# A change to a kernel

A Trainium2 kernel in raw Bass. Each change is traced through the code before it is run; then its result is given, and at the end why.

## The inputs

From the reference program:

~~~python
D_MODEL = 1024
BATCH = 1
SEQ = 1024
DEPTH = 1
GRID_W = 64
CTX_LEN = 256
RET_HEADS = 4
RET_DV = D_MODEL // (2 * RET_HEADS)
RET_DK = RET_DV // 2
HG_HEADS = 4
HG_DV = D_MODEL // (2 * HG_HEADS)
HG_DK = HG_DV
RET_QK_W = RET_HEADS * RET_DK
RET_V_W = RET_HEADS * RET_DV
HG_K_W = HG_HEADS * HG_DK
HG_V_W = HG_HEADS * HG_DV
PROJ_WIDTHS = (RET_QK_W, RET_QK_W, RET_V_W, RET_V_W, HG_K_W, HG_K_W, HG_K_W, HG_V_W, HG_V_W)
PROJ_W = sum(PROJ_WIDTHS)
CHUNK = 64
ROPE_BASE = 10000.0
EPS = 1e-6
N_EXPERTS = 32
TOP_K = 4
D_FF = D_MODEL
SWIGLU_LIMIT = 7.0
SWIGLU_ALPHA = 1.702
MOE_BLOCK = 128
kernel_name = "hybrid_retention_hgrn2_moe_dit"
_drawn_inputs = setup_inputs
def setup_inputs(seed: int = 0) -> dict:
    key = jax.random.key(seed)
    ks = jax.random.split(key, 20)
    f32 = jnp.float32
    sd = D_MODEL ** -0.5
    nrm = lambda k, s: jax.random.normal(k, s, f32)
    return {
        "x": nrm(ks[0], (BATCH, SEQ, D_MODEL)),
        "c": nrm(ks[1], (BATCH, D_MODEL)),
        "ctx": nrm(ks[2], (BATCH, CTX_LEN, D_MODEL)),
        "c_ctx": nrm(ks[3], (D_MODEL,)),
        "w_ada": nrm(ks[4], (DEPTH, D_MODEL, 6 * D_MODEL)) * sd,
        "b_ada": nrm(ks[5], (DEPTH, 6 * D_MODEL)) * 0.02,
        "norm_mix_w": 1.0 + 0.02 * nrm(ks[6], (DEPTH, D_MODEL)),
        "norm_ffn_w": 1.0 + 0.02 * nrm(ks[7], (DEPTH, D_MODEL)),
        "w_in": nrm(ks[8], (DEPTH, D_MODEL, PROJ_W)) * sd,
        "w_out": nrm(ks[9], (DEPTH, D_MODEL, D_MODEL)) * sd,
        "hg_lb": nrm(ks[10], (DEPTH + 1, 2, HG_K_W)) * 0.5,
        "hg_norm_w": 1.0 + 0.02 * nrm(ks[11], (DEPTH, HG_DV)),
        "router_w": nrm(ks[12], (DEPTH, D_MODEL, N_EXPERTS)) * sd,
        "router_b": nrm(ks[13], (DEPTH, N_EXPERTS)) * 0.01,
        "w1": nrm(ks[14], (DEPTH, N_EXPERTS, D_MODEL, 2 * D_FF)) * sd,
        "b1": nrm(ks[15], (DEPTH, N_EXPERTS, 2 * D_FF)) * 0.02,
        "w2": nrm(ks[16], (DEPTH, N_EXPERTS, D_FF, D_MODEL)) * (D_FF ** -0.5),
        "b2": nrm(ks[17], (DEPTH, N_EXPERTS, D_MODEL)) * 0.02,
        "norm_final_w": 1.0 + 0.02 * nrm(ks[18], (D_MODEL,)),
    }
def setup_inputs(seed=0):
    import zlib
    import numpy as np
    out = dict(_drawn_inputs(seed))
    spreads = {}
    factors = {'hg_lb': 2.714,
     'hg_norm_w': 2.982,
     'router_b': 2.855,
     'b1': 6.587,
     'b2': 8.0,
     'norm_final_w': 2.874}
    for name, (base, spread) in spreads.items():
        noise = np.random.default_rng([zlib.crc32(name.encode()), seed]).standard_normal(out[name].shape)
        drawn = base * np.exp(spread * noise) if base else spread * noise
        out[name] = jnp.asarray(drawn.astype(out[name].dtype))
    for name, factor in factors.items():
        out[name] = (out[name] * factor).astype(out[name].dtype)
    return out
~~~

## The kernel

This version passes the check below. Parts that the changes do not touch are left out, as marked.

~~~python
from contextlib import ExitStack
import numpy as np
import concourse.bass as bass
from concourse import mybir
F32 = mybir.dt.float32
F32R = mybir.dt.float32r
U32 = mybir.dt.uint32
I32 = mybir.dt.int32
ALU = mybir.AluOpType
ACT = mybir.ActivationFunctionType
AX = mybir.AxisListType
P = 128
D = 1024
KT = D // P
CTX, SEQ = 256, 1024
CT, LT = CTX // P, SEQ // P
# ... lines 17 to 19 left out
RDK = 64
HALF = RDK // 2
ADA = 6 * D
NE = 32
TOPK = 4
EPS = 1e-6
CAP = 256
LIMIT = 7.0
PARTS = SEQ // CAP
UNITS = NE + TOPK * SEQ // CAP
# ... lines 30 to 35 stand in the diff
def constants():
    p = np.arange(P)
    f = np.float32
    out = {"ident": np.eye(P, dtype=f)}
# ... lines 40 to 50 left out
    col = np.stack([np.stack([gf[i] ** (p + 1), gb[i] ** (P - p), RDK ** -0.5 * gf[i] ** (P - 1 - p), RDK ** -0.5 * gb[i] ** p,
# ... lines 52 to 67 left out
def alone(engine, passed):
    engine.sem_inc(passed, 1)
class Steps:
    def __init__(self, engine, sem, base=0):
        self.engine, self.sem, self.base, self.n = engine, sem, base, 0
    def did(self, ins):
        self.n += 1
        ins.then_inc(self.sem, 1)
        return self.n
    def wait(self, n=None):
        self.engine.wait_ge(self.sem, self.base + (self.n if n is None else n))
    def link(self, ins):
        self.did(ins)
# ... lines 81 to 87 stand in the diff
        at = -(-self.nc.sbuf_base // 32) * 32
        x = self.sb(name, shape)
        return x, self.nc.alloc_sbuf_tensor_at(name + "_r", shape, F32R, offset=at)
# ... lines 91 to 107 stand in the diff
        cols = t.sb("cols", [P, 48])
        sc = t.sb("sc", [P, 2, KT])
        scs = t.sb("scs", [P, 2, KT])
        square = t.sb("square", [P, D])
# ... lines 112 to 121 left out
        x_in = [t.sem(f"x_in{i}") for i in range(NT)]
        c_in = t.sem("c_in")
        acc_in = t.sem("acc_in")
        zeroed = t.sem("zeroed")
        squared = t.sem("squared")
        ms_ready = t.sem("ms_ready")
        root_ready = t.sem("root_ready")
        normed = t.sem("normed")
        turned = t.sem("turned")
        evacuated = t.sem("evacuated")
        cols_turned = t.sem("cols_turned")
        cols_ready = t.sem("cols_ready")
        silu_part = t.sem("silu_part")
        s_ready = t.sem("s_ready")
        ada_cols = t.sem("ada_cols")
        dve = t.sem("mod_dve")
        row_summed = t.sem("row_summed")
        row_ready = t.sem("row_ready")
        row_out = t.sem("row_out")
        lb_part = t.sem("lb_part")
        slots, landed, released = keep["slots"], keep["landed"], keep["released"]
        uT, lb, oml = keep["uT"], keep["lb"], keep["oml"]
# ... lines 144 to 150 stand in the diff
            sp.dma_start(dram["lists"], dram["empty_lists"]).then_inc(keep["emptied"], 16)
            sp.dma_start(dram["sum"][SEQ:, :], dram["spare_rows"]).then_inc(keep["emptied"], 16)
            sp.dma_start(ident[:], dram["ident"]).then_inc(keep["const_in"], 16)
            sp.dma_start(rows[0:16, :], dram["b_ada"][0, 0:2 * D].rearrange("(r p) -> r p", p=P)).then_inc(c_in, 16)
            sp.dma_start(rows[16:24, :], dram["norm_mix_w"][0].rearrange("(r p) -> r p", p=P)).then_inc(c_in, 16)
            sp.dma_start(rows[24:40, :], dram["hg_lb"].rearrange("a b (r p) -> (a b r) p", p=P)).then_inc(c_in, 16)
            sp.dma_start(sc[:, 0, :], dram["c"][0].rearrange("(p k) -> p k", k=KT)).then_inc(c_in, 16)
            sp.dma_start(sc[:, 1, :], dram["c_ctx"].rearrange("(p k) -> p k", k=KT)).then_inc(c_in, 16)
            sp.wait_ge(zeroed, 1)
            sp.dma_start(acc[0:1, :], dram["b_ada"][0:1, 2 * D:]).then_inc(acc_in, 16)
# ... lines 161 to 173 left out
        def _(act):
            act.wait_ge(c_in, 80)
            act.activation(scs[:], sc[:], ACT.Sigmoid).then_inc(silu_part, 1)
            act.wait_ge(cols_ready, 1)
            act.wait_ge(lb_part, 1)
            act.activation(lb[:], lbd[:], ACT.Sigmoid).then_inc(keep["lb_ready"], 1)
            for i in range(NT):
                act.wait_ge(x_in[i], 16)
                if i:
                    act.wait_ge(squared, i)
                act.activation(square[:], xt[:, i, :], ACT.Square, accum_out=ms[:, i:i + 1]).then_inc(squared, 1)
            act.wait_ge(ms_ready, 1)
            act.activation(rstd[:], ms[:], ACT.Sqrt).then_inc(root_ready, 1)
            for i in range(NT):
                for b in range(2):
                    n = 2 * i + b
                    act.wait_ge(turned, n + 1)
                    act.activation(uT[:, 4 * b:4 * b + 4, i * P:(i + 1) * P], tp[n % 4][:].rearrange("p (k t) -> p k t", k=4), ACT.Copy).then_inc(evacuated, 1)
            for j in range(8):
                act.wait_ge(row_summed, j + 1)
                act.activation(arow[:, j * 512:(j + 1) * 512], pr[j % 2][0:1, :], ACT.Copy).then_inc(row_ready, 1)
        @block.vector
        def _(v):
# ... lines 197 to 224 left out
            bias = cols[:, 0:16]
# ... lines 226 to 234 left out
        def _(pe):
# ... lines 236 to 262 left out
            pe.wait_ge(zeroed, 2)
            for j in range(8):
                n = PLAN.index((2 if j >= 4 else 1, KT - 1))
                pe.wait_ge(released[n % SLOTS], n // SLOTS + 1)
# ... lines 267 to 269 left out
def project(pe, out, uT, tile, w, cols):
    for k in range(KT):
        mm = pe.matmul(out, uT[:, k, tile * P:(tile + 1) * P], w[:, k, cols], start=(k == 0), stop=(k == KT - 1))
# ... lines 273 to 279 stand in the diff
        NM = len(FINE) + 1
# ... lines 281 to 300 left out
        stage = [t.sb(f"h_stage{i}", [P, 256]) for i in range(2)]
# ... lines 302 to 313 left out
        S = {x: t.sem("h_" + x) for x in names}
        slots, landed, released = keep["slots"], keep["landed"], keep["released"]
        staged = [t.sem(f"h_staged{i}") for i in range(2)]
# ... lines 317 to 324 left out
        STATES_AT = 1 + 3 * NL + 2 * (LT + 1)
# ... lines 326 to 332 stand in the diff
            for i in range(SLOTS):
                sp.wait_ge(released[i], b0)
            sp.dma_start(masks[:].rearrange("p a b -> p (a b)"), dram["masks"]).then_inc(S["const_in"], 16)
            sp.dma_start(scan[:], dram["scanmask"]).then_inc(S["const_in"], 16)
            sp.dma_start(nw[:], dram["hg_norm_w"].to_broadcast((P, P))).then_inc(S["const_in"], 16)
            with sp.Fori(0, HEADS) as h:
                at = [sp.snap(h * P + x) for x in (O_ZF, O_ZB, O_HQ, O_HV, O_HG)]
# ... lines 340 to 343 left out
                sp.dma_start(W[0][:, :, 0:P], win[:, :, bass.ds(at[0], P)]).then_inc(landed[0], 16)
                sp.dma_start(W[0][:, :, P:], win[:, :, bass.ds(at[1], P)]).then_inc(landed[0], 16)
                sp.wait_ge(S["v_done"], h * 3)
                alone(sp, S["s_passed"])
                sp.dma_start(W[1][:, :, 0:P], win[:, :, bass.ds(at[2], P)]).then_inc(landed[1], 16)
                sp.dma_start(W[1][:, :, P:], win[:, :, bass.ds(at[3], P)]).then_inc(landed[1], 16)
# ... lines 350 to 366 left out
        def _(pe):
# ... lines 368 to 479 left out
        def _(act):
            with act.Fori(0, HEADS) as h:
# ... lines 482 to 534 left out
                def take(n):
                    act.wait_ge(S["task_done"], h * TASKS + (n + 1))
                    act.wait_ge(staged[n % 2], h * (8 * TASKS) + 16 * (n // 2))
                    act.activation(stage[n % 2][:], pj[n % 2][:, 0:256], ACT.Copy).then_inc(S["task_taken"], 1)
# ... lines 539 to 552 left out
                alone(act, S["a_passed"])
# ... lines 554 to 559 stand in the diff
                g.wait_ge(S["u_done"], h * 6)
                g.tensor_tensor(c3(kdec[0]), c3(cum[0])[:, :, P - 1:P].to_broadcast((P, NT, P)), c3(cum[0]), ALU.subtract).then_inc(S["pool_sub"], 1)
                g.wait_ge(S["cumulated"], h * 2 + 2)
                g.tensor_tensor(cum[1][:], cumb[:], cum[1][:], ALU.subtract).then_inc(S["pool_sub"], 1)
                g.wait_ge(S["pool_sub"], h * 3 + 2)
                g.tensor_tensor(c3(qdec[1], 0, SEQ), c3(cumb, CTX)[:, :, P - 1:P].to_broadcast((P, LT, P)), c3(cum[1], CTX), ALU.subtract).then_inc(S["pool_sub"], 1)
                for half in range(2):
                    g.wait_ge(S["s_done"], h * LT + half * HT)
                    for l, hl in enumerate(LEVELS):
                        nb = HN // (2 * hl)
                        view = lambda x: x.rearrange("p (b f n) -> p b f n", f=2, n=hl)
                        fwd, bwd = (view(cum[d][:, CTX + half * HN:CTX + (half + 1) * HN]) for d in range(2))
                        k4, q4 = view(wk[:, l, :]), view(wq[:, l, :])
                        mf = fwd[:, :, 0, hl - 1:hl].to_broadcast((P, nb, hl))
                        mb = bwd[:, :, 1, 0:1].to_broadcast((P, nb, hl))
                        for out, x, y in ((k4[:, :, 0], mf, fwd[:, :, 0]), (k4[:, :, 1], bwd[:, :, 1], mb),
                                          (q4[:, :, 0], mb, bwd[:, :, 0]), (q4[:, :, 1], fwd[:, :, 1], mf)):
                            g.tensor_tensor(out, x, y, ALU.subtract).then_inc(S["lev_sub"], 1)
        @block.vector
        def _(v):
# ... lines 580 to 585 left out
            with v.Fori(0, HEADS) as h:
# ... lines 587 to 641 left out
                def pick(j):
                    v.wait_ge(S["s_done"], h * LT + (j + 1))
                    c.did(v.tensor_tensor(picked[:, 0:4, :], ps[2 * (j % 2)][:].rearrange("p (r n) -> p r n", r=4), masks[:, 0:4, :], ALU.mult))
                    c.link(v.tensor_tensor(picked[:, 4:NM, :], ps[2 * (j % 2) + 1][:, 0:(NM - 4) * P].rearrange("p (r n) -> p r n", n=P), masks[:, 4:NM, :], ALU.mult))
                    if j >= 2:
                        v.wait_ge(S["o_done"], h * LT + (j - 1))
                    v.tensor_reduce(st[j % 2][:], picked[:].rearrange("p r n -> p n r"), AX.X, ALU.add).then_inc(S["st_ready"], 1)
                    v.wait_ge(S["st_ready"], h * LT + (j + 1))
                    assert c.n == PICKED[j], (c.n, j)
# ... lines 651 to 666 left out
                for j in range(HT + 1, LT):
                    pick(j)
                finish(1)
# ... lines 670 to 676 stand in the diff
        sig = t.sb("r_sig", [P, HEADS, LT, P])
# ... lines 678 to 698 left out
        u_done states_ready s_done st_ready o_done squared root_ready o_ready""".split()
        S = {x: t.sem("r_" + x) for x in names}
# ... lines 701 to 707 stand in the diff
            def load(h):
                if h >= VQK:
                    sp.wait_ge(S["o_done"], 2 * (h - VQK + 1))
                    sp.wait_ge(S["kd_ready"], h - VQK + 1)
                sp.dma_start(vqk[h % VQK][:], dram["projected"][h * TASKS:h * TASKS + NT, :, :].rearrange("n p c -> p n c")).then_inc(vqk_in[h % VQK], 16)
            load(0)
            sp.dma_start(cos[:].rearrange("p a b -> p (a b)"), dram["cos"]).then_inc(S["trig_in"], 16)
            sp.dma_start(sin[:].rearrange("p a b -> p (a b)"), dram["sin"]).then_inc(S["trig_in"], 16)
            sp.dma_start(dcol[:], dram["retcols"]).then_inc(S["decay_in"], 16)
            sp.dma_start(decay[:], dram["retdecay"]).then_inc(S["decay_in"], 16)
            for h in range(1, VQK):
                load(h)
            for h in range(HEADS):
                sp.dma_start(raw_gate[:, h].rearrange("p (n i) c -> p n (i c)", i=2), dram["projected"][h * TASKS + NT:(h + 1) * TASKS, :, :].rearrange("n p c -> p n c")).then_inc(S["gate_in"], 16)
            sp.dma_start(keep["hg_o"][:], dram["merged"].rearrange("(i p) n -> p i n", p=P)[:, :, HEADS * P:]).then_inc(keep["hg_in"], 16)
            for j in range(SLOTS):
                sp.dma_start(keep["slots"][j][:].rearrange("p (k n) -> p k n", k=2), dram["w_out"][0].rearrange("(k p) n -> p k n", p=P)[:, 2 * j:2 * j + 2, :]).then_inc(keep["w_out_in"][j], 16)
            for h in range(VQK, HEADS):
                load(h)
        @block.tensor
        def _(pe):
# ... lines 729 to 776 left out
            for h in range(HEADS):
# ... lines 778 to 783 left out
                outputs(h)
# ... lines 785 to 790 stand in the diff
                act.wait_ge(S["rotated"], h + 1)
# ... lines 792 to 844 left out
        def _(v):
# ... lines 846 to 908 left out
                gate(h)
# ... lines 910 to 916 stand in the diff
        fw = t.sb("o_fw", [P, D])
        rw = t.sb("o_rw", [P, KT, NE])
        rb = t.sb("o_rb", [P, NE])
        earlier = t.sb("o_earlier", [P, P])
        tokens = t.sb("o_tokens", [P, LT])
# ... lines 922 to 928 stand in the diff
        h_ = [t.sb(f"o_h{j}", [P, D]) for j in range(2)]
        sq = t.sb("o_sq", [P, D])
# ... lines 931 to 936 left out
        top = t.sb("o_top", [P, LT, 8])
# ... lines 938 to 943 left out
        pick = t.sb("o_pick", [P, LT, TOPK, NE])
# ... lines 945 to 950 left out
        more = t.sb("o_more", [NE, 3, PARTS])
# ... lines 952 to 955 left out
        py = [t.ps(f"o_py{j}", [P, 2, 512]) for j in range(2)]
# ... lines 957 to 969 stand in the diff
        def _(sp):
            def load(i):
                if i >= XS:
                    sp.wait_ge(S["h_ready"], i - XS + 1)
                sp.dma_start(x[i % XS][:], dram["x"][0][i * P:(i + 1) * P, :]).then_inc(x_in[i % XS], 16)
            for n, dst in enumerate((g1, shift, scale)):
                sp.dma_start(dst[:], dram["ada_rows"][:, n * D:(n + 1) * D].to_broadcast((P, D))).then_inc(S["const_in"], 16)
            sp.dma_start(fw[:], dram["norm_ffn_w"].to_broadcast((P, D))).then_inc(S["const_in"], 16)
# ... lines 978 to 980 left out
            sp.dma_start(rb[:], dram["router_b"].to_broadcast((P, NE))).then_inc(S["const_in"], 16)
            sp.dma_start(tokens[:], dram["tokens"]).then_inc(S["const_in"], 16)
            sp.dma_start(experts[:], dram["experts"]).then_inc(S["const_in"], 16)
            sp.dma_start(iota[:], dram["unit_ids"]).then_inc(S["const_in"], 16)
# ... lines 985 to 990 stand in the diff
                if i + XS < LT:
# ... lines 992 to 997 stand in the diff
        @block.tensor
        def _(pe):
# ... lines 1000 to 1066 left out
        def _(act):
# ... lines 1068 to 1081 left out
            def turned_rows(i):
                for n in range(2):
                    act.wait_ge(S["v_turned"], 2 * i + n + 1)
                    act.wait_ge(S["logits_done"], i)
                    act.activation(vT[:, 4 * n:4 * n + 4, :], tb[n][:].rearrange("p (k n) -> p k n", k=4), ACT.Copy).then_inc(S["vT_ready"], 1)
            act.wait_ge(S["set"], 3)
            for j in range(SLOTS):
                act.wait_ge(keep["w_out_in"][j], 16)
                act.activation(whi[j][:], raw[j][:], ACT.Copy).then_inc(S["whi_made"], 1)
                if j == 0:
                    high_rows(0)
            for i in range(LT):
                if i:
                    root(i - 1)
                if i + 1 < LT:
# ... lines 1097 to 1108 stand in the diff
            def low_rows(i):
                for n in range(2):
                    v.wait_ge(S["mhi_ready"], 2 * i + n + 1)
                    at = (slice(None), slice(4 * n, 4 * n + 4), slice(None))
                    v.tensor_tensor(mlo[i % 2][at], tb[n][:].rearrange("p (k n) -> p k n", k=4), mhi[i % 2][at].bitcast(F32), ALU.subtract).then_inc(S["mlo_ready"], 1)
            def residual(i):
                h = h_[i % 2]
                v.wait_ge(S["y_done"], i + 1)
# ... lines 1117 to 1130 left out
            def choose(i):
# ... lines 1132 to 1139 left out
                shape = (P, TOPK, NE)
# ... lines 1141 to 1143 left out
                v.wait_ge(S["seen_ready"], i + 1)
                v.tensor_tensor(seen[:, i + 1, :], seen[:, i, :], sel[:, i, :], ALU.add).then_inc(S["seen_ready"], 1)
            def targets(i):
# ... lines 1147 to 1151 left out
                v.tensor_copy(desti[:, four], dest[:, four]).then_inc(S["dest_ready"], 1)
                v.wait_ge(S["exped"], i + 1)
                c.link(v.tensor_reduce(den[:, i:i + 1], ex[:, i, :], AX.X, ALU.add))
                c.link(v.reciprocal(den[:, i:i + 1], den[:, i:i + 1]))
                v.tensor_scalar(pairs[:, i, :, 1], ex[:, i, :], den[:, i:i + 1], None, ALU.mult).then_inc(S["pairs_ready"], 1)
            v.memset(ones[:], 1.0).then_inc(S["set"], 1)
# ... lines 1158 to 1163 stand in the diff
                if j == 0:
                    low_rows(0)
            v.wait_ge(S["const_in"], 16 * NCONST)
            c.did(v.tensor_scalar(base[:], experts[:], float(SEQ), None, ALU.mult))
            c.did(v.tensor_copy(pairs[:, :, :, 0], tokens[:].unsqueeze(2).to_broadcast((P, LT, TOPK))))
            c.link(v.scalar_tensor_tensor(scale[:], scale[:], 1.0, fw[:], ALU.add, ALU.mult))
            for i in range(LT):
# ... lines 1171 to 1175 left out
                    low_rows(i + 1)
                if i:
# ... lines 1178 to 1183 stand in the diff
            targets(LT - 2)
            choose(LT - 1)
            targets(LT - 1)
            ids = iota[:, UNITS:UNITS + 1]
            begin, begin_all = iota[:, UNITS + 1:UNITS + 1 + PARTS], iota[:, UNITS + 1 + PARTS:]
            v.wait_ge(S["counted"], 1)
# ... lines 1190 to 1195 stand in the diff
            c.link(v.tensor_copy(cnt[:, 1:2], pl[0:NE, 0:1]))
            c.link(v.tensor_tensor(more[:, 2, :], cnt[:, 1:2].to_broadcast((NE, PARTS)), iota[:, 0:PARTS], ALU.add))
# ... lines 1198 to 1200 left out
            c.link(v.tensor_reduce(keep["own"][0:NE], mine[:].rearrange("e j u -> e u j"), AX.X, ALU.add))
            c.did(v.tensor_scalar(units[:, 0, :], keep["own"][0:NE], ids, None, ALU.mult))
# ... lines 1203 to 1208 left out
            v.sem_inc(S["unit_step"], 1)
            for at in range(NE, P, NE):
                c.did(v.tensor_copy(keep["own"][at:at + NE], keep["own"][0:NE]))
            v.wait_ge(S["counted"], 3)
            v.tensor_copy(keep["units"][:], pl[0:1, 0:4 * UNITS]).then_inc(S["units_done"], 1)
# ... lines 1214 to 1222 stand in the diff
                    g.wait_ge(S["dest_ready"], n // TOPK + 1)
                    g.wait_ge(S["pairs_ready"], n // TOPK + 1)
# ... lines 1225 to 1267 stand in the diff
        def expert_of(e, u):
            return e.value_load(U[0:1, bass.ds(u, 1)], min_val=0, max_val=NE - 1)
        def count_of(e, u):
            return e.value_load(U[0:1, bass.ds(u + UNITS, 1)], min_val=0, max_val=SEQ)
        def groups_of(nb):
# ... lines 1273 to 1275 left out
            rows = [first + 2 * nb + r for r in range(2)]
            return step, act, rows
# ... lines 1278 to 1319 stand in the diff
            def gather(b):
                g.indirect_dma_start(xg[b][:], None, dram["v_rows"], bass.IndirectOffsetOnAxis(ap=idx_next[:, b:b + 1], axis=0),
                                     bounds_check=SEQ - 1, oob_is_err=False).then_inc(gath[b], 16)
# ... lines 1323 to 1330 stand in the diff
                load_lists(u + 1)
                g.wait_ge(S["next_ready"], u + 2)
# ... lines 1333 to 1339 left out
                g.wait_ge(S["scattered"], u * (16 * NB))
                g.wait_ge(S["y_taken"], u * 2 + 2)
                g.wait_ge(S["now_ready"], u + 1)
# ... lines 1343 to 1354 left out
            g.wait_ge(S["scattered"], n_units * (16 * NB))
# ... lines 1356 to 1362 left out
        def _(pe):
            n_units = units_of(pe)
            def turn(src, at, bank):
                for k in range(4):
                    tt = pe.transpose(tb[bank][:, k * P:(k + 1) * P], src[:, (4 * at + k) * P:(4 * at + k + 1) * P], ident[:])
                return tt
# ... lines 1369 to 1375 stand in the diff
                def body(nb):
# ... lines 1377 to 1392 left out
                    def products(i, b):
                        out = acc[ACC_OF[i // 2]]
                        if i % 2 == 0:
                            col = (i // 2 % 2) * D + (i // 4) * 512
# ... lines 1397 to 1408 left out
                    def first_two():
# ... lines 1410 to 1416 left out
                        for i in range(2):
                            products(i, 1).then_inc(S["piece_done"], 1)
                    def down(i, between=None):
                        pe.wait_ge(S["wlo_made"], u * PIECES + (i + 1))
                        for j in range(2):
                            out = acc[Y_ACC[j]]
                            for b in range(nb):
                                if i == 8:
                                    pe.matmul(out[:, b, :], pick2[:], bias[:, j * 512:(j + 1) * 512], start=True, stop=False)
                                for k in range(2):
                                    w = slice(k * D + j * 512, k * D + (j + 1) * 512)
                                    kk = 2 * (i - 8) + k
                                    mm = three(out[:, b, :], ahi, alo, kk, slice(b * P, (b + 1) * P), whi[i % RING][:, w], wlo[i][:, w], kk == KT - 1)
# ... lines 1430 to 1436 stand in the diff
                            turn_rows(1, r, r)
# ... lines 1438 to 1459 left out
                    down(11)
# ... lines 1461 to 1483 stand in the diff
                def body(nb):
                    step, act_group, row_group = groups_of(nb)
                    def part(to, k4, b, g):
# ... lines 1487 to 1515 left out
                    high(14, u)
# ... lines 1517 to 1531 stand in the diff
                v.tensor_tensor(wlo[i % PIECES][:], raw[i % PIECES][:], whi[i % RING][:].bitcast(F32), ALU.subtract).then_inc(S["wlo_made"], 1)
            def next_index(loads):
                v.wait_ge(S["lists_in"], loads)
                v.tensor_copy(idx_next[:], lists[:, :, 0]).then_inc(S["next_ready"], 1)
            def low_part(to, hi, k4, b, g, count, step):
                v.wait_ge(S["hi_made"], count)
                at = (slice(None), slice(4 * k4, 4 * k4 + 4), slice(b * P, (b + 1) * P))
                v.tensor_tensor(to[at], tb[g % 2][:].rearrange("p (k n) -> p k n", k=4), hi[at].bitcast(F32), ALU.subtract).then_inc(S["lo_made"], step)
# ... lines 1540 to 1553 stand in the diff
                v.wait_ge(S["next_ready"], u + 1)
                v.wait_ge(S["now_ready"], u)
                v.wait_ge(S["y_taken"], u * 2)
                v.tensor_copy(gate_mid[:], lists[:, :, 1]).then_inc(S["gates_ready"], 1)
                v.tensor_copy(idx_mid[:], idx_next[:]).then_inc(S["mid_ready"], 1)
                def body(nb):
# ... lines 1560 to 1562 left out
                    def gated(hf):
                        v.wait_ge(S["piece_done"], u * PIECES + (4 * hf + 2))
                        v.tensor_scalar(glu[:, 0:nb], acc[ACC_OF[2 * hf]][:, 0:nb], LIMIT, None, ALU.min).then_inc(S["glu_ready"], 1)
                    def linear(hf):
                        l_ = lin[hf][:, 0:nb]
                        n = u * 2 + (hf + 1)
                        v.wait_ge(S["piece_done"], u * PIECES + (4 * hf + 4))
# ... lines 1570 to 1604 left out
                    v.wait_ge(S["piece_done"], u * PIECES + 9)
# ... lines 1606 to 1610 left out
                    v.wait_ge(S["scattered"], u * (16 * NB))
                    v.wait_ge(S["mid_ready"], u + 1)
                    v.tensor_copy(idx_now[:], idx_mid[:]).then_inc(S["now_ready"], 1)
                    v.wait_ge(S["gates_ready"], u + 1)
                    rest(14, u)
                    v.wait_ge(S["piece_done"], u * PIECES + PIECES)
                    take(0)
                    take(1)
# ... lines 1619 to 1632 stand in the diff
            for i in range(LT):
                sp.dma_start(x[:, i, :], dram["sum"][i * P:(i + 1) * P, :]).then_inc(x_in[i], 16)
            sp.dma_start(nw[:], dram["norm_final_w"].rearrange("(a n) -> a n", a=1).to_broadcast((P, D))).then_inc(w_in, 16)
            for i in range(LT):
                sp.wait_ge(ready, i + 1)
                sp.dma_start(dram["out"][0, i * P:(i + 1) * P, :], x[:, i, :]).then_inc(out, 16)
            sp.wait_ge(out, 16 * LT)
        @block.scalar
        def _(act):
            for i in range(LT):
                act.wait_ge(x_in[i], 16)
                if i:
                    act.wait_ge(squared, i)
                act.activation(sq[:], x[:, i, :], ACT.Square, accum_out=ms[:, i:i + 1]).then_inc(squared, 1)
            for i in range(LT):
                act.wait_ge(ms_ready, i + 1)
                act.activation(ms[:, i:i + 1], ms[:, i:i + 1], ACT.Sqrt).then_inc(root_ready, 1)
        @block.vector
        def _(v):
            v.wait_ge(w_in, 16)
            for i in range(LT):
                r = ms[:, i:i + 1]
                v.wait_ge(squared, i + 1)
                v.tensor_scalar(r, r, 1.0 / D, EPS, ALU.mult, ALU.add).then_inc(ms_ready, 1)
            for i in range(LT):
                r = ms[:, i:i + 1]
                v.wait_ge(root_ready, i + 1)
                v.reciprocal(r, r).then_inc(inv_ready, 1)
                v.wait_ge(inv_ready, i + 1)
                v.scalar_tensor_tensor(x[:, i, :], x[:, i, :], r, nw[:], ALU.mult, ALU.mult).then_inc(ready, 1)
IN = ["x", "c", "ctx", "c_ctx", "w_ada", "b_ada", "norm_mix_w", "norm_ffn_w", "w_in", "w_out", "hg_lb",
      "hg_norm_w", "router_w", "router_b", "w1", "b1", "w2", "b2", "norm_final_w"]
def build(nc, dram, stages=99):
    with ExitStack() as ctx:
# ... lines 1667 to 1669 left out
        dram["sum"] = nc.dram_tensor("sum", [SEQ + CAP, D], F32, kind="Internal").ap()
        dram["lists"] = nc.dram_tensor("lists", [NE * SEQ, 2], F32, kind="Internal").ap()
        dram["projected"] = nc.dram_tensor("projected", [HEADS * TASKS, P, 256], F32, kind="Internal").ap()
# ... lines 1673 to 1682 stand in the diff
            modulate(nc, m, dram, keep)
# ... lines 1684 to 1686 left out
        keep["own"] = m.sb("own", [P, UNITS])
        with ExitStack() as mix:
            t = Machine(nc, mix)
            keep["ret_o"] = t.sb("ret_o", [P, HEADS, LT, P])
# ... lines 1691 to 1696 stand in the diff
            experts(nc, m, dram, keep)
# ... lines 1698 to 1702 left out
    arrays, dram = {}, {}
# ... lines 1704 to 1712 left out
~~~

## The check

Each version is built for the chip and then run in the instruction-level simulator with its race detector on. The run must end, and the outputs must be finite and agree with the reference within bounds. A version can fail by a data race, a semaphore race, a deadlock, NaN or inf, wrong values, a read of memory that it has not written, or a refusal by the build. The simulator fills memory that was never written with NaN and refuses most reads of bytes that still belong to an earlier tile.

## Change 1, to the kernel above

~~~diff
--- before.py
+++ after.py
@@ -30,6 +30,8 @@
 SLOTS = 4
 WSLOT = 2048
 TASKS = NT + LT // 2
+PIECES, RING = 12, 4
+SBUF_TOP = 229344
 LEVELS = [64, 32, 16, 8, 4, 2, 1]
 FINE = LEVELS[2:]
 O_RQ, O_RK, O_RV, O_RG, O_HQ, O_ZF, O_ZB, O_HV, O_HG = 0, 256, 512, 1024, 1536, 2048, 2560, 3072, 3584
@@ -81,7 +83,7 @@
         self.wait()
 class Machine:
     def __init__(self, nc, ctx):
-        self.nc, self.ctx, self.sems = nc, ctx, []
+        self.nc, self.ctx, self.sem_ctx, self.sems = nc, ctx, ctx, []
     def sb(self, name, shape, dt=F32):
         return self.ctx.enter_context(self.nc.sbuf_tensor(name, shape, dt))
     def sb_twice(self, name, shape):
@@ -91,17 +93,20 @@
     def ps(self, name, shape=(P, 512), dt=F32):
         return self.ctx.enter_context(self.nc.psum_tensor(name, list(shape), dt))
     def sem(self, name):
-        self.sems.append(self.ctx.enter_context(self.nc.semaphore(name)))
+        self.sems.append(self.sem_ctx.enter_context(self.nc.semaphore(name)))
         return self.sems[-1]
-    def clear(self):
-        with self.nc.Block() as block:
-            @block.gpsimd
-            def _(g):
-                for x in self.sems:
-                    g.sem_clear(x)
+    def stage(self, keep):
+        self.sem_ctx, self.sems, self.stale = ExitStack(), [], keep["stale"].sems
+        old = keep["stale"]
+        keep["stale"] = self
+        self.ctx.callback(old.sem_ctx.close)
+        return self
+    def clear_stale(self, g):
+        for x in self.stale:
+            g.sem_clear(x)
 def modulate(nc, m, dram, keep):
     with ExitStack() as ctx:
-        t = Machine(nc, ctx)
+        t = Machine(nc, ctx).stage(keep)
         xt = t.sb("xt", [P, NT, D])
         acc = t.sb("acc", [P, 4 * D])
         rows = t.sb("rows", [48, P])
@@ -144,7 +149,6 @@
         ident = keep["ident"]
         others = [(g, k) for g in (1, 2) for k in range(KT)]
         PLAN = [(0, n // 3) if n % 3 == 0 else others[n - n // 3 - 1] for n in range(3 * KT)]
-        ctx.callback(t.clear)
         block = ctx.enter_context(nc.Block())
         @block.sync
         def _(sp):
@@ -273,7 +277,7 @@
     return mm
 def hgrn2(nc, m, dram, keep):
     with ExitStack() as ctx:
-        t = Machine(nc, ctx)
+        t = Machine(nc, ctx).stage(keep)
         HT = LT // 2
         HN = HT * P
         NL = len(LEVELS)
@@ -326,7 +330,6 @@
         PICKED = [STATES_AT + 2 * (j + 1) for j in range(HT)]
         PICKED += [PICKED[-1] + 3 * NL + 2] + [PICKED[-1] + 3 * NL + 3 + 2 * (j + 1) for j in range(HT - 1)]
         STEPS = PICKED[-1] + 1
-        ctx.callback(t.clear)
         block = ctx.enter_context(nc.Block())
         @block.sync
         def _(sp):
@@ -554,6 +557,7 @@
                 act.dma_start(dram["merged"].rearrange("(i p) n -> p i n", p=P)[:, :, bass.ds(at_o, P)], o[:]).then_inc(S["o_out"], 16)
         @block.gpsimd
         def _(g):
+            t.clear_stale(g)
             with g.Fori(0, HEADS) as h:
                 c3 = lambda x, a=0, z=N: x[:, a:z].rearrange("p (i n) -> p i n", n=P)
                 g.wait_ge(S["cumulated"], h * 2 + 1)
@@ -670,7 +674,7 @@
                 assert c.n == STEPS, c.n
 def retention(nc, m, dram, keep):
     with ExitStack() as ctx:
-        t = Machine(nc, ctx)
+        t = Machine(nc, ctx).stage(keep)
         VQK = 3
         vqk = [t.sb(f"r_vqk{i}", [P, NT, 256]) for i in range(VQK)]
         raw_gate = t.sb("r_raw_gate", [P, HEADS, LT, P])
@@ -701,7 +705,6 @@
         vqk_in = [t.sem(f"r_vqk_in{i}") for i in range(VQK)]
         o = keep["ret_o"]
         ident = keep["ident"]
-        ctx.callback(t.clear)
         block = ctx.enter_context(nc.Block())
         @block.sync
         def _(sp):
@@ -785,6 +788,12 @@
                 if not last:
                     scores(h + 1, 0)
                     updates(h + 1)
+        @block.gpsimd
+        def _(g):
+            t.clear_stale(g)
+        @block.gpsimd
+        def _(g):
+            t.clear_stale(g)
         @block.scalar
         def _(act):
             def decayed(h):
@@ -910,7 +919,7 @@
             finish(HEADS - 1)
 def route(nc, m, dram, keep):
     with ExitStack() as ctx:
-        t = Machine(nc, ctx)
+        t = Machine(nc, ctx).stage(keep)
         XS = 4
         g1 = t.sb("o_g1", [P, D])
         scale, shift = t.sb("o_scale", [P, D]), t.sb("o_shift", [P, D])
@@ -922,7 +931,6 @@
         experts = t.sb("o_experts", [P, NE])
         base = t.sb("o_base", [P, NE])
         ones = t.sb("o_ones", [P, P])
-        whi = [t.sb(f"o_whi{j}", [P, WSLOT], F32R) for j in range(SLOTS)]
         x = [t.sb(f"o_x{j}", [P, D]) for j in range(XS)]
         mhi = [t.sb(f"o_mhi{j}", [P, KT, P], F32R) for j in range(2)]
         mlo = [t.sb(f"o_mlo{j}", [P, KT, P], F32R) for j in range(2)]
@@ -957,13 +965,15 @@
         pl, pp = t.ps("o_pl"), t.ps("o_pp")
         names = """rw_in late_in const_in dve set whi_made wlo_made m_turned mhi_ready mlo_ready y_done h_ready squared root_ready v_ready
         v_turned vT_ready logits_done lg_ready top_ready exped sel_ready placed_done pairs_ready
-        dest_ready scattered seen_ready counted unit_step units_done""".split()
+        dest_ready scattered seen_ready counted unit_step units_done
+        zeroed bias_in bias_high bias_ready first_high""".split()
         S = {n: t.sem("o_" + n) for n in names}
         v_out, sum_out = ([t.sem(f"o_{n}{j}") for j in range(2)] for n in ("v_out", "sum_out"))
         x_in = [t.sem(f"o_x_in{j}") for j in range(XS)]
         ident = keep["ident"]
-        raw, wlo = keep["slots"], keep["slots_r"]
-        ctx.callback(t.clear)
+        raw, wlo, whi = keep["slots"], keep["slots_r"], keep["whi"]
+        yo, bias = keep["yo"], keep["bias"]
+        assert nc.sbuf_base <= keep["top"]
         block = ctx.enter_context(nc.Block())
         NCONST = 8
         @block.sync
@@ -985,6 +995,10 @@
             sp.dma_start(earlier[:], dram["earlier"]).then_inc(S["late_in"], 16)
             for i in range(2, XS):
                 load(i)
+            sp.wait_ge(S["zeroed"], 1)
+            for i in range(2):
+                sp.dma_start(yo[i * NE:(i + 1) * NE].rearrange("p b n -> p (b n)"), dram["b1"][0]).then_inc(S["bias_in"], 16)
+                sp.dma_start(yo[(i + 2) * NE:(i + 3) * NE, 0, :], dram["b2"][0]).then_inc(S["bias_in"], 16)
             for i in range(LT):
                 sp.wait_ge(S["h_ready"], i + 1)
                 sp.dma_start(dram["sum"][i * P:(i + 1) * P, :], h_[i % 2][:]).then_inc(sum_out[i % 2], 16)
@@ -992,6 +1006,9 @@
                     load(i + XS)
                 sp.wait_ge(S["v_ready"], i + 1)
                 sp.dma_start(dram["v_rows"][i * P:(i + 1) * P, :], vv[i % 2][:]).then_inc(v_out[i % 2], 16)
+            sp.wait_ge(S["y_done"], LT)
+            for i in range(SLOTS):
+                load_piece(sp, dram, keep, raw[i], i, slice(0, 1))
             for j in range(2):
                 sp.wait_ge(v_out[j], 16 * LT // 2)
                 sp.wait_ge(sum_out[j], 16 * LT // 2)
@@ -1097,12 +1114,20 @@
                     high_rows(i + 1)
                 if i >= 2:
                     exponents(i - 2)
+                if i == 2:
+                    act.wait_ge(S["bias_in"], 16 * 4)
+                    act.activation(bias[:], yo[:].rearrange("p b n -> p (b n)"), ACT.Copy).then_inc(S["bias_high"], 1)
                 if i:
                     turned_rows(i - 1)
             root(LT - 1)
             exponents(LT - 2)
             turned_rows(LT - 1)
             exponents(LT - 1)
+            act.wait_ge(S["y_done"], LT)
+            for i in range(RING - 1):
+                act.wait_ge(keep["w_in"][i], 16)
+                act.activation(whi[i][:], raw[i][:], ACT.Copy).then_inc(S["first_high"], 1)
+            act.wait_ge(S["first_high"], RING - 1)
         @block.vector
         def _(v):
             c = Steps(v, S["dve"])
@@ -1158,6 +1183,7 @@
             v.memset(seen[:, 0, :], 0.0).then_inc(S["seen_ready"], 1)
             v.memset(den[:], 0.0).then_inc(S["set"], 1)
             v.memset(eps[:], EPS).then_inc(S["set"], 1)
+            v.memset(yo[:], 0.0).then_inc(S["zeroed"], 1)
             for j in range(SLOTS):
                 v.wait_ge(S["whi_made"], j + 1)
                 v.tensor_tensor(wlo[j][:], raw[j][:], whi[j][:].bitcast(F32), ALU.subtract).then_inc(S["wlo_made"], 1)
@@ -1178,6 +1204,14 @@
                     normed(i - 1)
                 if i >= 2:
                     targets(i - 2)
+                if i == 2:
+                    v.wait_ge(S["bias_high"], 1)
+                if i in (2, 3):
+                    rows = slice((2 * i - 3) * NE, (2 * i - 2) * NE)
+                    v.tensor_tensor(bias[rows], yo[rows].rearrange("p b n -> p (b n)"), bias[rows].bitcast(F32), ALU.subtract).then_inc(S["bias_ready"], 1)
+                if i == 4:
+                    for one_hot in keep["pick"]:
+                        c.did(v.memset(one_hot[:].bitcast(F32), 0.0))
             residual(LT - 1)
             choose(LT - 2)
             normed(LT - 1)
@@ -1190,6 +1224,7 @@
             c.link(v.tensor_copy(cnt[:, 0:1], pl[0:NE, 0:1]))
             c.link(v.tensor_tensor(more[:, 1, :], cnt[:, 0:1].to_broadcast((NE, PARTS)), begin, ALU.subtract))
             c.link(v.tensor_scalar(more[:, 0, :], more[:, 1, :], 0.0, None, ALU.is_gt))
+            c.link(v.memset(more[0:1, 0, 0:1], 1.0))
             v.tensor_reduce(n_parts[:], more[:, 0, :], AX.X, ALU.add).then_inc(S["unit_step"], 1)
             v.wait_ge(S["unit_step"], 1)
             v.wait_ge(S["counted"], 2)
@@ -1214,9 +1249,11 @@
             v.wait_ge(S["units_done"], 1)
             v.tensor_scalar(keep["units"][:, 2 * UNITS + 1:2 * UNITS + 2], pl[0:1, 2 * UNITS:2 * UNITS + 1], -1.0, None, ALU.add).then_inc(S["units_done"], 1)
             v.wait_ge(S["units_done"], 2)
+            v.wait_ge(S["bias_ready"], 2)
             c.wait()
         @block.gpsimd
         def _(g):
+            t.clear_stale(g)
             g.wait_ge(keep["emptied"], 32)
             for n in range(LT * TOPK):
                 if n % TOPK == 0:
@@ -1225,43 +1262,61 @@
                 g.indirect_dma_start(dram["lists"], bass.IndirectOffsetOnAxis(ap=desti[:, n:n + 1], axis=0),
                                      pairs[:, n // TOPK, n % TOPK, :], None).then_inc(S["scattered"], 16)
             g.wait_ge(S["scattered"], 16 * TOPK * LT)
+def shared(nc, keep):
+    at = SBUF_TOP
+    def top(name, shape, dt=F32):
+        nonlocal at
+        at -= 4 * int(np.prod(shape[1:]))
+        return nc.alloc_sbuf_tensor_at(name, shape, dt, offset=at)
+    keep["whi"] = [top(f"whi{i}", [P, WSLOT], F32R) for i in range(RING)]
+    keep["yo"] = top("yo", [P, CAP // P, D])
+    keep["bias"] = top("bias", [P, 2 * D], F32R)
+    keep["pick"] = [top(f"pick{i}", [P, P], F32R) for i in (1, 2)]
+    keep["top"] = at
+def load_piece(sp, dram, keep, raw, i, e):
+    w = (dram["w1"] if i < 8 else dram["w2"])[0][e, :, :].rearrange("a (k p) n -> p (a k) n", p=P)
+    if i < 8:
+        col = (i // 2 % 2) * D + (i // 4) * 512
+        w = w[:, i % 2 * (KT // 2):(i % 2 + 1) * (KT // 2), col:col + 512]
+        to = raw[:].rearrange("p (k n) -> p k n", k=KT // 2)
+    else:
+        w = w[:, 2 * (i - 8):2 * (i - 8) + 2, :]
+        to = raw[:].rearrange("p (k n) -> p k n", k=2)
+    sp.dma_start(to, w).then_inc(keep["w_in"][i], 16)
 def experts(nc, m, dram, keep):
     with ExitStack() as ctx:
-        t = Machine(nc, ctx)
+        t = Machine(nc, ctx).stage(keep)
         NB = CAP // P
-        PIECES, RING, AHEAD = 12, 4, 2
         KH = KT // 2
         more = [t.sb_twice(f"e_slot{i}", [P, WSLOT]) for i in range(SLOTS, PIECES)]
         raw = keep["slots"] + [x[0] for x in more]
         wlo = keep["slots_r"] + [x[1] for x in more]
-        whi = [t.sb(f"e_whi{i}", [P, WSLOT], F32R) for i in range(RING)]
+        whi, yo, bias = keep["whi"], keep["yo"], keep["bias"]
+        pick1, pick2 = keep["pick"]
+        w_in = keep["w_in"]
         xhi, xlo = t.sb("e_xhi", [P, KT, CAP], F32R), t.sb("e_xlo", [P, KT, CAP], F32R)
         ahi, alo = t.sb("e_ahi", [P, KT, CAP], F32R), t.sb("e_alo", [P, KT, CAP], F32R)
         xg = [t.sb(f"e_xg{i}", [P, D]) for i in range(NB)]
-        yo = t.sb("e_yo", [P, NB, D])
         glu, sig = t.sb("e_glu", [P, NB, 512]), t.sb("e_sig", [P, NB, 512])
         lin = [t.sb(f"e_lin{i}", [P, NB, 512]) for i in range(2)]
         g2 = t.sb("e_g2", [P, D])
         spark = t.sb("e_spark", [1, 1])
-        bias = t.sb("e_bias", [P, 2 * D], F32R)
-        pick1, pick2 = t.sb("e_pick1", [P, P], F32R), t.sb("e_pick2", [P, P], F32R)
         lists = t.sb("e_lists", [P, NB, 2])
         idx_next = t.sb("e_idx_next", [P, NB], U32)
         idx_mid, gate_mid = t.sb("e_idx_mid", [P, NB], U32), t.sb("e_gate_mid", [P, NB])
         idx_now = t.sb("e_idx_now", [P, NB], U32)
         acc = [t.ps(f"e_acc{i}", [P, NB, 512]) for i in range(3)]
         tb = [t.ps(f"e_tb{i}") for i in range(2)]
-        names = """const_in set bias_high bias_ready lists_in mid_ready next_ready now_ready pick_ready gates_ready whi_made wlo_made
+        names = """const_in set lists_in mid_ready next_ready now_ready pick_ready gates_ready whi_made wlo_made
         piece_done glu_ready lin_ready mix_ready sig_made act_ready turned hi_made lo_made y_taken scattered
         g_passed a_passed s_passed""".split()
         S = {n: t.sem("e_" + n) for n in names}
-        w_in = [t.sem(f"e_w_in{i}") for i in range(PIECES)]
         gath = [t.sem(f"e_gath{i}") for i in range(NB)]
         ident, U, own = keep["ident"], keep["units"], keep["own"]
+        assert nc.sbuf_base <= keep["top"]
         FIRST, GROUPS = 2, 8
         ACC_OF = [0, 1, 2, 0]
         Y_ACC = [1, 2]
-        ctx.callback(t.clear)
         block = ctx.enter_context(nc.Block())
         def units_of(e):
             return e.snap(e.value_load(U[0:1, 2 * UNITS:2 * UNITS + 1], min_val=2, max_val=UNITS - 1))
@@ -1278,42 +1333,26 @@
         @block.sync
         def _(sp):
             sp.dma_start(g2[:], dram["ada_rows"][:, 3 * D:].to_broadcast((P, D))).then_inc(S["const_in"], 16)
-            sp.wait_ge(S["set"], NB + 1)
-            for i in range(2):
-                sp.dma_start(yo[i * NE:(i + 1) * NE].rearrange("p b n -> p (b n)"), dram["b1"][0]).then_inc(S["const_in"], 16)
-                sp.dma_start(yo[(i + 2) * NE:(i + 3) * NE, 0, :], dram["b2"][0]).then_inc(S["const_in"], 16)
-            def load(i, e):
-                w = (dram["w1"] if i < 8 else dram["w2"])[0][bass.ds(e, 1), :, :].rearrange("a (k p) n -> p (a k) n", p=P)
-                if i < 8:
-                    col = (i // 2 % 2) * D + (i // 4) * 512
-                    w = w[:, i % 2 * KH:(i % 2 + 1) * KH, col:col + 512]
-                    to = raw[i][:].rearrange("p (k n) -> p k n", k=KH)
-                else:
-                    w = w[:, 2 * (i - 8):2 * (i - 8) + 2, :]
-                    to = raw[i][:].rearrange("p (k n) -> p k n", k=2)
-                sp.dma_start(to, w).then_inc(w_in[i], 16)
             n_units = units_of(sp)
             before_last = sp.snap(sp.value_load(U[0:1, 2 * UNITS + 1:2 * UNITS + 2], min_val=1, max_val=UNITS - 2))
-            e0 = expert_of(sp, 0)
-            for i in range(PIECES):
-                load(i, e0)
+            for i in range(SLOTS, PIECES):
+                load_piece(sp, dram, keep, raw[i], i, slice(0, 1))
             with sp.Fori(0, before_last) as u:
                 en = expert_of(sp, u + 1)
                 for i in range(PIECES):
                     sp.wait_ge(S["piece_done"], u * PIECES + (i + 1))
                     alone(sp, S["s_passed"])
-                    load(i, en)
+                    load_piece(sp, dram, keep, raw[i], i, bass.ds(en, 1))
             e1 = expert_of(sp, n_units)
             for i in range(RING - 1):
                 sp.wait_ge(S["piece_done"], before_last * PIECES + (i + 1))
                 alone(sp, S["s_passed"])
-                load(i, e1)
+                load_piece(sp, dram, keep, raw[i], i, bass.ds(e1, 1))
             for i in range(RING - 1):
                 sp.wait_ge(w_in[i], n_units * 16 + 16)
                 alone(sp, S["s_passed"])
         @block.gpsimd
         def _(g):
-            g.wait_ge(S["set"], NB + 1)
             def load_lists(u):
                 at = g.value_load(U[0:1, bass.ds(u + 3 * UNITS, 1)], min_val=0, max_val=NE * SEQ - CAP)
                 g.dma_start(lists[:], dram["lists"][bass.ds(at, CAP), :].rearrange("(b p) c -> p b c", p=P)).then_inc(S["lists_in"], 16)
@@ -1323,8 +1362,10 @@
             n_units = units_of(g)
             load_lists(0)
             g.wait_ge(S["next_ready"], 1)
+            g.wait_ge(S["set"], NB)
             for b in range(NB):
                 gather(b)
+            t.clear_stale(g)
             with g.Fori(0, n_units) as u:
                 g.wait_ge(S["mid_ready"], u + 1)
                 alone(g, S["g_passed"])
@@ -1369,7 +1410,6 @@
             pe.wait_ge(gath[0], 16)
             for r in range(FIRST):
                 turn(xg[0], r, r % 2).then_inc(S["turned"], 1)
-            pe.wait_ge(S["bias_ready"], 2)
             with pe.Fori(0, n_units) as u:
                 cnt = count_of(pe, u)
                 base = u * GROUPS + FIRST
@@ -1430,7 +1470,7 @@
                             if j == 0 and between:
                                 between()
                         mm.then_inc(S["piece_done"], 1)
-                    pe.wait_ge(S["pick_ready"], u * 2 + 4)
+                    pe.wait_ge(S["pick_ready"], u * 2 + 2)
                     if nb == 2:
                         pe.wait_ge(gath[1], u * 16 + 16)
                         for r in range(2):
@@ -1461,23 +1501,17 @@
                 by_size(pe, cnt, body)
         @block.scalar
         def _(act):
-            act.wait_ge(S["const_in"], 16 * 5)
-            act.activation(bias[:], yo[:].rearrange("p b n -> p (b n)"), ACT.Copy).then_inc(S["bias_high"], 1)
+            act.sem_inc(S["whi_made"], RING - 1)
             n_units = units_of(act)
-            def high(i, u, ahead=True):
+            def high(i, u):
                 act.wait_ge(w_in[i % PIECES], (u + i // PIECES) * 16 + 16)
-                if i < RING and ahead:
-                    act.wait_ge(S["piece_done"], u * PIECES)
-                elif ahead:
-                    act.wait_ge(S["piece_done"], u * PIECES + (i - RING + 1))
+                act.wait_ge(S["piece_done"], u * PIECES + max(0, i - RING + 1))
                 act.activation(whi[i % RING][:], raw[i % PIECES][:], ACT.Copy).then_inc(S["whi_made"], 1)
             def high_part(to, k4, b, g, count, step):
                 act.wait_ge(S["turned"], count)
                 act.activation(to[:, 4 * k4:4 * k4 + 4, b * P:(b + 1) * P], tb[g % 2][:].rearrange("p (k n) -> p k n", k=4), ACT.Copy).then_inc(S["hi_made"], step)
             for r in range(FIRST):
                 high_part(xhi, r, 0, r, r + 1, 1)
-            for i in range(RING - 1):
-                high(i, 0, ahead=False)
             with act.Fori(0, n_units) as u:
                 cnt = count_of(act, u)
                 base = u * GROUPS + FIRST
@@ -1517,15 +1551,8 @@
                 by_size(act, cnt, body)
         @block.vector
         def _(v):
-            v.memset(yo[:], 0.0).then_inc(S["set"], 1)
             for x in xg:
                 v.memset(x[:], 0.0).then_inc(S["set"], 1)
-            v.memset(pick1[:].bitcast(F32), 0.0).then_inc(S["pick_ready"], 1)
-            v.memset(pick2[:].bitcast(F32), 0.0).then_inc(S["pick_ready"], 1)
-            v.wait_ge(S["bias_high"], 1)
-            for at in (1, 3):
-                rows = slice(at * NE, (at + 1) * NE)
-                v.tensor_tensor(bias[rows], yo[rows].rearrange("p b n -> p (b n)"), bias[rows].bitcast(F32), ALU.subtract).then_inc(S["bias_ready"], 1)
             n_units = units_of(v)
             def rest(i, u):
                 v.wait_ge(S["whi_made"], u * PIECES + (i + 1))
@@ -1540,14 +1567,13 @@
             def pick(u):
                 v.tensor_copy(pick1[0:2 * NE], own[0:2 * NE, bass.ds(u, 1)].to_broadcast((2 * NE, P))).then_inc(S["pick_ready"], 1)
                 v.tensor_copy(pick2[2 * NE:], own[2 * NE:, bass.ds(u, 1)].to_broadcast((2 * NE, P))).then_inc(S["pick_ready"], 1)
+            pick(0)
+            rest(0, 0)
             next_index(16)
+            rest(1, 0)
             for r in range(FIRST):
                 low_part(xlo, xhi, r, 0, r, r + 1, 1)
-            for i in range(RING - 1):
-                rest(i, 0)
-            v.wait_ge(S["pick_ready"], 2)
-            v.tensor_copy(pick1[0:2 * NE], own[0:2 * NE, 0:1].to_broadcast((2 * NE, P))).then_inc(S["pick_ready"], 1)
-            v.tensor_copy(pick2[2 * NE:], own[2 * NE:, 0:1].to_broadcast((2 * NE, P))).then_inc(S["pick_ready"], 1)
+            rest(2, 0)
             with v.Fori(0, n_units) as u:
                 cnt = count_of(v, u)
                 base = u * GROUPS + FIRST
@@ -1619,14 +1645,13 @@
                 by_size(v, cnt, body)
 def finish(nc, m, dram, keep):
     with ExitStack() as ctx:
-        t = Machine(nc, ctx)
+        t = Machine(nc, ctx).stage(keep)
         x = t.sb("f_x", [P, LT, D])
         sq = t.sb("f_sq", [P, D])
         nw = t.sb("f_nw", [P, D])
         ms = t.sb("f_ms", [P, LT])
         w_in, squared, ms_ready, root_ready, inv_ready, ready, out = (t.sem("f_" + n) for n in ("w_in", "squared", "ms_ready", "root_ready", "inv_ready", "ready", "out"))
         x_in = [t.sem(f"f_x_in{i}") for i in range(LT)]
-        ctx.callback(t.clear)
         block = ctx.enter_context(nc.Block())
         @block.sync
         def _(sp):
@@ -1673,10 +1698,11 @@
         dram["merged"] = nc.dram_tensor("merged", [SEQ, D], F32, kind="Internal").ap()
         slots = [m.sb_twice(f"slot{i}", [P, WSLOT]) for i in range(SLOTS)]
         keep = dict(
-            slots=[x[0] for x in slots], slots_r=[x[1] for x in slots],
+            stale=Machine(nc, ExitStack()), slots=[x[0] for x in slots], slots_r=[x[1] for x in slots],
             landed=[m.sem(f"landed{i}") for i in range(SLOTS)], released=[m.sem(f"released{i}") for i in range(SLOTS)],
             ident=m.sb("ident", [P, P]), const_in=m.sem("const_in"),
             lb=m.sb("lb", [P, 8]), oml=m.sb("oml", [P, 8]), lb_ready=m.sem("lb_ready"), emptied=m.sem("emptied"), bound_part=m.sem("bound_part"), u_ready=m.sem("u_ready"), w_out_in=[m.sem(f"w_out_in{i}") for i in range(SLOTS)], hg_in=m.sem("hg_in"),
+            w_in=[m.sem(f"w_in{i}") for i in range(PIECES)],
         )
         with ExitStack() as mix:
             keep["uT"] = Machine(nc, mix).sb("uT", [P, KT, N])
@@ -1691,6 +1717,7 @@
             keep["hg_o"] = t.sb("hg_o", [P, LT, HEADS * P])
             if stages >= 2:
                 retention(nc, m, dram, keep)
+            shared(nc, keep)
             if stages >= 3:
                 route(nc, m, dram, keep)
         if stages >= 4:
~~~

### Trace

1. The hunks in order.
   - Constants: `PIECES, RING = 12, 4` and `SBUF_TOP = 229344`.
   - `Machine`: `clear` goes; `stage` and `clear_stale` arrive.
   - `modulate`, `hgrn2`, `retention`, `route`, `experts`, `finish`: staged semaphores. `hgrn2`, `retention` (twice), `route` and `experts` clear on gpsimd.
   - `route`: `whi`, `yo`, `bias` come from `keep`. It gains the bias load and split, the `pick` memsets, the loads of pieces 0 to 3 and three high copies. `more[0:1, 0, 0:1]` is forced to 1.
   - `shared` and `load_piece` are new.
   - `experts`: the bias set-up and its waits go; `pick_ready` is rebased; `whi_made` is pre-incremented by 3; the prologues are reordered.
   - `build`: `stale`, `w_in`, and the call of `shared`.

2. Staged semaphores. Are any handed out again before they are cleared? `self.ctx.callback(old.sem_ctx.close)` frees stage n-1's semaphores when stage n exits, and stage n's gpsimd stream runs `clear_stale` on exactly those. `modulate`'s are cleared in `hgrn2` and become free for `retention`; `route`'s are cleared in `experts` and become free for `finish`. `finish` clears none, but no stage follows it. The callback is registered first, so it runs after the block's own exit. Each cleared semaphore belongs to a finished block and nothing in the new block waits on it. This closes.

3. The doubled `@block.gpsimd` in `retention`. Both bodies only clear `hgrn2`'s semaphores, on one engine. A second clear of a zero value changes nothing, and `retention`'s own semaphores are different ones. Whether the builder accepts two functions for one engine is not shown, so no finding rests on it.

4. `shared`. Four `whi` of 8192 bytes make 32768; `yo` adds 2·1024·4 = 8192, `bias` 8192, and the picks 2·512 = 1024. The total is 50176, so `top` = 229344 − 50176 = 179168. `experts` below it: slots 32768, `more` 65536, xhi/xlo/ahi/alo 32768, xg 8192, glu and sig 8192, lin 8192, g2 4096. These make 159744, plus `ident` 512, `own` 192, units about 800 and some small tiles, near 161400. A 16384-byte start offset would give about 177800, still under 179168. The exact base is not printed; the assertion appears to hold.

5. Bias in `route`. DVE memsets `yo`, `zeroed` = 1; SP waits for it, then starts four DMAs, `bias_in` = 64. ACT at i = 2 waits 64 and copies `yo` into `bias`. DVE at i = 2 waits `bias_high` 1 and subtracts rows 32:64, then rows 96:128 at i = 3, as the old `for at in (1, 3)` did. Can ACT and DVE wait on each other at i = 2? DVE's wait comes after the printed `normed(i - 1)` and `targets(i - 2)`; ACT's copy precedes `turned_rows(1)`, and DVE needs nothing from that before its wait. The final `v.wait_ge(S["bias_ready"], 2)` finishes the split inside the block. This closes, and it replaces PE's removed `bias_ready` wait.

6. Weight prefetch in `route`. SP waits `y_done` = LT = 8, then overwrites the four slots. Each slot was read by ACT (`whi_made`), rewritten in place by DVE (`wlo_made`) and read by PE, whose completion is `y_done`. The `whi` overwrite on ACT also waits 8 and `w_in[i]` 16. Is the prefetched expert right? The memset gives expert 0 part 0 whatever its count, so unit 0 is expert 0. It is linked between the comparison and the `n_parts` reduction, which closes the question.

7. `w_in` totals. `w_in[0]` gets 1 load in `route`, `before_last` in the loop and 1 at the end, n_units + 1 in all; the last wait is `n_units * 16 + 16`. `w_in[3]` gets n_units. `high(i, u)` with max(0, i − 3) equals the old thresholds at i = 3 (0), 4 (1) and 14 (11). The pre-increment of 3 on `whi_made` precedes all ACT copies of this block, so `rest(3, 0)` still needs the fourth. These agree.

8. `experts` prologue order. DVE: two memsets (`set` = 2), `pick(0)`, `rest(0, 0)`, `next_index(16)`, `rest(1, 0)`, `low_part`. Pool loads the lists, waits `next_ready` 1 and `set` 2, then gathers; PE waits `gath[0]`, turns; ACT makes `hi_made`; DVE proceeds. No cycle. `pick_ready` is 2 after `pick(0)`, and PE waits u·2 + 2, so 2 at u = 0 and 4 at u = 1. `own`, the pick memsets and `units` are finished in `route` through `c.wait()` and `units_done`.

9. Which waits went with the removed bias block? The old ACT prologue had `act.wait_ge(S["const_in"], 16 * 5)`, then the copy with `bias_high`; DVE had `v.wait_ge(S["bias_high"], 1)` before anything else. Of those five DMAs, four were the bias and the first was `sp.dma_start(g2[:], ...).then_inc(S["const_in"], 16)`. That DMA stays in `experts`, and it alone now increments `const_in`.

10. Who waits for `g2` now? DVE's whole prologue is printed, from the `xg` memsets through `rest(2, 0)`, and holds no `const_in` wait. ACT's has none, Pool's printed lines have none, and PE waits only for `gath[0]`. The use of `g2` is in left-out lines, presumably where `take` forms the output. Could a left-out wait cover it? An old wait for 80 would now never be met, since the count stops at 16. A wait for 16 would have been redundant in the old code, where the `bias_high` chain already covered DVE.

11. Does another chain order it? SP issues `g2` before pieces 4 to 11, and ACT waits for their `w_in`. The Trainium skill's page "DMA: Bandwidth & Descriptors" says completion is not FIFO per issuing engine and that the author's ordering is the transfer's own completion semaphore. The same page says an engine's increment lands after that engine's earlier writes, so with both transfers on 16 engines the bytes would in practice have landed before a later `w_in` reaches 16. That is timing on silicon, not an edge made by `g2`'s own semaphore; a detector following each DMA's semaphore sees `const_in` unread. The block barrier does not help, since DMA and use share one block.

12. Weighing. Steps 2 and 4 to 8 close on their counts; step 3 leaves a small doubt about the builder. The strongest finding is the `g2` load, whose only visible wait was removed with the bias set-up: a DMA write of SBUF against the output stage's read with no semaphore between them. What speaks against it is a hidden wait for 16, or a detector that takes one queue as ordered. The forecast is a data race on `e_g2` in `experts`, with a pass the next likeliest result.

Verdict before the run: it fails with a data race (chance of passing: 42 in 100).

### Result

The version passed the check. It also gave the right result on a Trainium2 chip.

## Why change 1 passed

A near version deadlocked:

~~~text
DeadlockException: Deadlock detected!
simulate(): machine quiescent with 29 timeline(s) still parked — deadlock:
  core 0 I-4789: parked on SemWait { wait: SyncWait { sync_type: semaphore, id: 137, ant_name: Some("e_piece_done"), wait_mode: sem_ge_reg, wait_value: None, wait_reg: Some("SP_tmp_4786") }, receive_overhead_ns: 0 }
  core 0 I-4974: parked on SemWait { wait: SyncWait { sync_type: semaphore, id: 143, ant_name: Some("e_next_ready"), wait_mode: sem_ge_imm, wait_value: Some(1), wait_reg: None }, receive_overhead_ns: 8 }
[cut]
~~~

From that version to this one:

~~~diff
--- before.py
+++ after.py
@@ -1502,4 +1502,5 @@
         @block.scalar
         def _(act):
+            act.sem_inc(S["whi_made"], RING - 1)
             n_units = units_of(act)
             def high(i, u):
@@ -1512,5 +1513,4 @@
             for r in range(FIRST):
                 high_part(xhi, r, 0, r, r + 1, 1)
-            act.sem_inc(S["whi_made"], RING - 1)
             with act.Fori(0, n_units) as u:
                 cnt = count_of(act, u)
~~~

The easiest place to break was the reordered prologue in `experts`. DVE now runs `rest(0, 0)` before `next_index(16)`, and `rest(0, 0)` waits `whi_made` ≥ 1. The copies behind that count are made in `route`, where `act.wait_ge(S["first_high"], RING - 1)` finishes them. ACT only has to post the count. It does so with `act.sem_inc(S["whi_made"], RING - 1)` as its first instruction, so DVE passes, posts `next_ready`, Pool gathers, PE turns and ACT's `high_part` can run.

The near version put that increment after `high_part`. That closes a cycle: DVE waits for `whi_made`; ACT waits for `turned` before posting it; PE waits for `gath[0]`; Pool waits for `next_ready` 1; DVE posts `next_ready` only after `rest(0, 0)`. The message shows `e_next_ready` ≥ 1 unmet, likely Pool's `g.wait_ge(S["next_ready"], 1)`, and an `e_piece_done` wait, likely SP's loop, which is a consequence. Moving that one line is the whole difference between the runs. The rule comes from the code: a wait must not stand ahead of the increments on which its own producer depends.

The trace in hindsight. Steps 10 to 12 were wrong to forecast a race on `g2`. The consumer is in left-out lines, and step 10 presumed its waits. Step 11 then set aside an order it had cited. The Trainium skill's DMA page says each engine's semaphore increment lands only after that engine's earlier writes. By its rule for k, `g2` and the pieces have 128 partitions outermost, so both use 16 engines. SP issues `g2` before pieces 4 to 11, and `high(i, u)` waits their `w_in`, so a consumer behind a product of those pieces is likely ordered. Whether that order or an unseen wait satisfied the detector cannot be told from the print.

Step 8 wrote "No cycle" without following `rest(0, 0)` to its `whi_made` wait. Step 7 had named the pre-increment, but neither step showed that it must precede `high_part`. Step 9 said DVE waited `bias_high` "before anything else"; five memsets came first.

To carry over. When a prologue is reordered so that an engine waits on a count before posting one of its own, follow that count to its increment and check that nothing ahead of it on its engine depends on the waiter. Before calling a removed DMA wait a race, check whether a later awaited DMA from the same queue covers the same engines, as the DMA page describes.
